# A change to a kernel

A Trainium2 kernel in Tile. Each change is traced through the code before it is run; then its result is given, and at the end why.

## The inputs

From the reference program:

~~~python
D_MODEL = 1024
BATCH = 1
SEQ = 128
DEPTH = 1
DEC_BATCH = 1
DEC_SEQ = 512
PAST_LEN = 128
GRID_W = 64
D_HYENA = 1024
N_HEADS = 16
HEAD_DIM = 64
D_ATTN = N_HEADS * HEAD_DIM
WIN_ROWS_MAX = 8
WIN_COLS = 16
FILTER_EMB = 33
FILTER_BANDS = (FILTER_EMB - 1) // 2
FILTER_HIDDEN = 64
DECAY_TARGET = 1e-2
FAST_DECAY_PCT = 0.3
SLOW_DECAY_PCT = 1.5
MIN_DECAY = math.log(DECAY_TARGET) / SLOW_DECAY_PCT
MAX_DECAY = math.log(DECAY_TARGET) / FAST_DECAY_PCT
DECAY_SHIFT = 0.05
LN_EPS = 1e-5
ALPHA = (2.0 * DEPTH) ** 0.25
BETA = (8.0 * DEPTH) ** -0.25
D_IN = 4 * D_HYENA + 4 * D_ATTN + 2 * D_MODEL
NEG_INF = -1e30
kernel_name = "hyena_natten_gated_deepnorm_step"
_drawn_inputs = setup_inputs
def setup_inputs(seed: int = 0) -> dict:
    key = jax.random.key(seed)
    ks = jax.random.split(key, 24)
    def nrm(k, shape, s):
        return jax.random.normal(k, shape, jnp.float32) * s
    return {
        "x_prompt": nrm(ks[0], (BATCH, SEQ, D_MODEL), 1.0),
        "x_sample": nrm(ks[1], (DEC_BATCH, DEC_SEQ, D_MODEL), 1.0),
        "c": nrm(ks[2], (DEC_BATCH, D_MODEL), 1.0),
        "cache_k": nrm(ks[3], (DEC_BATCH, DEPTH, PAST_LEN, N_HEADS, HEAD_DIM), 1.0),
        "cache_v": nrm(ks[4], (DEC_BATCH, DEPTH, PAST_LEN, N_HEADS, HEAD_DIM), 1.0),
        "c_ctx": nrm(ks[5], (D_MODEL,), 1.0),
        "w_ada": nrm(ks[6], (DEPTH, D_MODEL, 3 * D_MODEL), 0.5 * D_MODEL ** -0.5),
        "b_ada": nrm(ks[7], (DEPTH, 3 * D_MODEL), 0.02),
        "w_in": nrm(ks[8], (DEPTH, D_MODEL, D_IN), D_MODEL ** -0.5),
        "conv_w": nrm(ks[9], (DEPTH, 3, 3 * D_HYENA), 0.5),
        "conv_b": nrm(ks[10], (DEPTH, 3 * D_HYENA), 0.02),
        "filt_w1": nrm(ks[11], (DEPTH, FILTER_EMB, FILTER_HIDDEN), FILTER_EMB ** -0.5),
        "filt_b1": nrm(ks[12], (DEPTH, FILTER_HIDDEN), 0.1),
        "filt_w2": nrm(ks[13], (DEPTH, FILTER_HIDDEN, FILTER_HIDDEN), FILTER_HIDDEN ** -0.5),
        "filt_b2": nrm(ks[14], (DEPTH, FILTER_HIDDEN), 0.1),
        "filt_w3": nrm(ks[15], (DEPTH, FILTER_HIDDEN, 2 * D_HYENA), 0.1 * FILTER_HIDDEN ** -0.5),
        "filt_freq": 1.0 + nrm(ks[16], (DEPTH, 2, FILTER_HIDDEN), 0.1),
        "hyena_d": nrm(ks[17], (DEPTH, D_HYENA), 0.5),
        "rpb": nrm(ks[18], (DEPTH, N_HEADS, 2 * WIN_ROWS_MAX - 1, 2 * WIN_COLS - 1), 0.1),
        "w_bh": nrm(ks[19], (DEPTH, D_HYENA, D_MODEL), BETA * D_HYENA ** -0.5),
        "w_ba": nrm(ks[20], (DEPTH, D_ATTN, D_MODEL), BETA * D_ATTN ** -0.5),
        "w_out": nrm(ks[21], (DEPTH, D_MODEL, D_MODEL), BETA * D_MODEL ** -0.5),
        "ln_g": 1.0 + nrm(ks[22], (DEPTH, D_MODEL), 0.01),
        "ln_b": nrm(ks[23], (DEPTH, D_MODEL), 0.01),
    }
def setup_inputs(seed=0):
    import zlib
    import numpy as np
    out = dict(_drawn_inputs(seed))
    spreads = {}
    factors = {'c': 2.863,
     'cache_k': 8.0,
     'cache_v': 8.0,
     'conv_w': 3.017,
     'conv_b': 8.0,
     'filt_w1': 4.364,
     'filt_b1': 8.0,
     'filt_w2': 4.569,
     'filt_b2': 8.0,
     'filt_w3': 4.2,
     'filt_freq': 8.0,
     'hyena_d': 4.01,
     'rpb': 8.0,
     'w_bh': 3.058,
     'w_ba': 4.928,
     'w_out': 2.879,
     'ln_g': 5.65,
     'ln_b': 5.817}
    for name, (base, spread) in spreads.items():
        noise = np.random.default_rng([zlib.crc32(name.encode()), seed]).standard_normal(out[name].shape)
        drawn = base * np.exp(spread * noise) if base else spread * noise
        out[name] = __import__('jax').numpy.asarray(drawn.astype(out[name].dtype))
    for name, factor in factors.items():
        out[name] = (out[name] * factor).astype(out[name].dtype)
    return out
~~~

## The kernel

This version passes the check below. Parts that the changes do not touch are left out, as marked.

~~~python
import math
from contextlib import ExitStack
import numpy as np
import concourse.bass as bass
import concourse.tile as tile
from concourse import mybir
from concourse._compat import with_exitstack
F32 = mybir.dt.float32
F32R = mybir.dt.float32r
AF = mybir.ActivationFunctionType
ALU = mybir.AluOpType
PSUM = bass.MemoryType.PSUM
D = 1024
LP = 128
LS = 512
NK = 8
NT = 640
# ... lines 18 to 27 left out
T_Q, T_K, T_V, T_GA, T_MH, T_MA, T_BH, T_BA, T_WO = 32, 40, 48, 56, 64, 72, 80, 88, 96
# ... lines 29 to 37 left out
def tile_hyena_natten_step(ctx: ExitStack, tc: tile.TileContext, a, o):
    nc = tc.nc
    P = 128
    def f(ap):
        return ap.bitcast(F32)
# ... lines 43 to 46 left out
    pinned = [True]
    last = []
    def load_to(dst, src):
        ins = nc.sync.dma_start(dst, src)
        last[:] = [ins]
        if pinned[0]:
            tc.keep_in_program_order(ins)
    def weave(main, side, n_main, n_side):
        done, taken = 0, 0
        for _ in main:
            done += 1
            while taken * n_main < done * n_side:
                if next(side, StopIteration) is StopIteration:
                    break
                taken += 1
        for _ in side:
            pass
    def now(gen):
        while True:
            try:
                next(gen)
# ... lines 68 to 70 left out
    const = left.enter_context(tc.tile_pool(name="const", bufs=1))
    wp = left.enter_context(tc.tile_pool(name="wp", bufs=2))
    yhp = left.enter_context(tc.tile_pool(name="yhp", bufs=1))
    hp = right.enter_context(tc.tile_pool(name="hp", bufs=1, side="right"))
# ... lines 75 to 83 left out
    def row(pool, tag, name, dt=F32, bufs=NK + 1, n=NT):
        return pool.tile([P, NT + 4 if tag == "yh" else NT], dt, tag=tag, bufs=bufs, name=name)[:, :n]
    out = {"x0": {}}
    dram = ctx.enter_context(tc.tile_pool(name="dram", bufs=1, space=bass.MemoryType.DRAM))
    yh_d, ya_d, mh_d, ma_d, yu_d = (dram.tile([NK, P, NT], F32, tag=t, name=t) for t in ("yh_d", "ya_d", "mh_d", "ma_d", "yu_d"))
    v_d = dram.tile([4, P, 1280], F32, tag="v_d", name="v_d")
    tok_d = dram.tile([16, P, NT], F32, tag="tok_d", name="tok_d")
    def load_pack(i):
        pack = const.tile([P, sum(n for _, n in PACKS[i])], F32, tag=f"pack{i}", name=f"pack{i}")
        load_to(pack[:], a[f"pack{i}"])
# ... lines 94 to 99 left out
    bss = const.tile([P, 2, NK], F32, tag="bss", name="bss")
    class Rows:
        def __init__(self, tag, name):
            self.most = hp.tile([P, NK - 2, NT], F32R, tag=tag, name=name)
# ... lines 104 to 110 left out
    st = const.tile([P, NK, 32], F32, tag="st", name="st")
    early, raws, banks = {}, {}, {}
    def wraw(i):
        raws[i] = wp.tile([P, 1024], F32, tag="raw", name=f"raw{i}")
        load_to(raws[i][:], a["wall"][i])
    def wtile(i, eng=None, dst=None, width=P):
        if i in early:
            return early.pop(i)
        if i not in raws:
            wraw(i)
        if dst is None:
            wh = wp.tile([P, 1024], F32R, tag="wh", name=f"wh{i}")
            wl = wp.tile([P, 1024], F32R, tag="wl", bufs=3, name=f"wl{i}")
            dst = [wh[:]], [wl[:]]
        raw, n = raws.pop(i), 1024 // len(dst[0])
        if eng == "dma":
            (wh,), (wl,) = dst
            nc.scalar.activation(wl, raw[:], AF.Copy, scale=-1.0)
            nc.gpsimd.dma_start(wl, a["wall"][i], accum_op=ALU.add)
            nc.scalar.activation(wh, raw[:], AF.Copy)
        else:
            for j, (wh, wl) in enumerate(zip(*dst)):
                split(wh, wl, raw[:, n * j : n * j + n], eng)
        return [[w[c // n][:, c % n : c % n + width] for c in range(0, 1024, width)] for w in dst]
# ... lines 135 to 138 left out
    def bank(i, ps_pair=None):
        return ps_pair or [acc(f"mm{i}_{hf}") for hf in range(2)]
    def accumulate(ps, w, k, xh, xl, lead=(0, 1, 2)):
        passes = (w[0], xh), (w[0], xl), (w[1], xh)
        for i in lead:
            wt, x = passes[i]
            for hf in range(2):
                nc.tensor.matmul(
                    ps[hf][:, :HALF], wt[k], x[:, hf * HALF : (hf + 1) * HALF],
                    start=(i == 0 and k == 0), stop=(i == lead[2] and k == NK - 1), skip_group_check=True,
                )
    def proj(i, xh=None, xl=None, eng=None, dst=None):
        if i in banks:
            return banks.pop(i)
        w = wtile(i, eng, dst)
        ps = bank(i)
        for k in range(NK):
            accumulate(ps, w, k, xh[k] if xh else hH[:, k], xl[k] if xl else hL[:, k])
            if k < NK - 1:
# ... lines 158 to 165 left out
    def temp(tag, name, bufs=1):
# ... lines 167 to 192 left out
    def hidden_layers():
        hf1 = temp("u", "hf1", 4)[:64]
        yield from sin_layer(64, out["fs1"], out["fw1"][:33], out["zemb"], hf1)
        hf2 = temp("minus", "hf2")[:]
        yield from sin_layer(P, out["fs2"], out["fw2"][:64], hf1, hf2)
# ... lines 198 to 200 left out
    def ada(ch, ps, raw):
        load_to(raw, a["wada"][ch])
        for t in range(2):
            for j in range(4):
                kt = 4 * t + j
                nc.tensor.matmul(
                    ps[32 * j : 32 * j + 32, :], st[:, kt, :], raw[:, P * kt : P * kt + P],
                    start=(t == 0), stop=(t == 1), skip_group_check=True, tile_position=(0, 32 * j),
                )
    def prologue():
# ... lines 211 to 216 left out
        def work(items, ps):
            for item in items.split():
                if item[0] == "w":
                    for _ in range(int(item[1:])):
                        nc.tensor.matmul(ps[:, 256:], hid[:, :P], hid[:, :256], start=True, stop=True, skip_group_check=True)
                else:
                    i, j = int(item[0]), int(item[1])
                    accumulate(banks[i], early[i], j, hH[:, j], hL[:, j], lead=(0, 1, 2) if j < 1 else (0, 2, 1))
        def begin(i, dst=None, ps_pair=None):
            early[i] = wtile(i, dst=dst)
            banks[i] = bank(i, ps_pair)
        def step(n):
            for _ in range(n):
                next(filt, None)
        th0 = const.tile([P, 2 * NK], F32, tag="th0", name="th0")
# ... lines 232 to 238 left out
        nc.vector.tensor_copy(bss[:, 0], out["bss"][:, :NK])
        nc.vector.tensor_scalar_add(bss[:, 1], out["bss"][:, NK:], 1.0)
        for k in range(NK):
# ... lines 242 to 246 left out
            row_ = hwa.tile([P, 2 * P], F32, tag="fb", bufs=2, name=f"row{k}")
            nc.scalar.activation(row_[:], psa[:, : 2 * P], AF.Copy)
            step(layers[k][0])
            xt = row(yhp, "yh", f"xt{k}")
            load_to(xt[:], a["xT"][:, k])
            if k == 0:
                load_pack(1)
                out["zemb"] = temp("u", "zemb", 4)[:33]
                load_to(out["zemb"], a["zemb"])
# ... lines 256 to 281 left out
            elif k == 1:
                w1 = [row(yhp, "yh", f"w1_{i}", F32R)[:, :512] for i in range(4)]
                begin(1, (w1[:2], w1[2:]), (aux("mm1lo"), aux("mm1hi")))
            elif k == 7:
                w9 = hw.tile([P, 2, 1024], F32R, tag="X", name="w9")
                early[9] = wtile(9, dst=([w9[:, 0]], [w9[:, 1]]))
                load_filter(0)
                out["dft"] = hw.tile([P, 2560], F32, tag="F", name="draw")
                for i in range(2):
                    load_to(out["dft"][:, i * 1280 : i * 1280 + 1280], a["dft"][:, i * 1280 : i * 1280 + 1280])
# ... lines 292 to 298 left out
    def dft_consts():
        raw = out["dft"]
        for i in range(4):
            cs = slice(i * 640, i * 640 + 640)
            for ins in split(dftH[:].rearrange("p a b c d -> p (a b c d)")[:, cs], dftL[:].rearrange("p a b c d -> p (a b c d)")[:, cs], raw[:, cs]):
# ... lines 304 to 310 left out
    def load_decay(q, cls):
        pre[q, cls] = hwa.tile([P, 256], F32, tag="dec", bufs=2, name=f"dec{q}_{cls}")
        load_to(pre[q, cls][:], a["decay"][:, q, cls])
    def load_filter(q):
        pre[q] = hwa.tile([P, 512], F32, tag="sd", bufs=2, name=f"w3_{q}")
        load_to(pre[q][:], a["fw3"][:, q])
        load_decay(q, 0)
        load_decay(q, 2)
    def filter_spectrum(q):
# ... lines 320 to 336 left out
        def src(cls):
            ps = aux(f"fl{q}_{cls}")
# ... lines 339 to 344 left out
            sd = hwa.tile([P, 2, 256], F32, tag="fb", bufs=2, name=f"sd{q}_{cls}")
            nc.vector.tensor_tensor(sd[:], two(ps[:]), dec[:].unsqueeze(1).to_broadcast([P, 2, 256]), op=ALU.mult)
            sh = hw.tile([P, 2, 256], F32R, tag="shl", bufs=4, name=f"sh{q}_{cls}")
            sl = hw.tile([P, 2, 256], F32R, tag="shl", bufs=4, name=f"sl{q}_{cls}")
# ... lines 349 to 393 left out
    for i in range(2):
# ... lines 395 to 398 left out
        zss.append(zs)
# ... lines 400 to 408 left out
    def conv_tile(i, dst):
        lo, hi = yield from proj(i, eng="dma")
# ... lines 411 to 425 left out
    def gate_tile(i, dst, eng=None):
        ps = yield from proj(i, eng=eng)
# ... lines 428 to 430 left out
    def quarter_head(q):
        us = []
        out[f"u{q}"] = us
        for i in range(2):
# ... lines 435 to 437 left out
            yield from conv_tile(n, u)
            yield
            yield from conv_tile(8 + n, x1)
            nc.vector.tensor_tensor(u[:, :NG], u[:, :NG], x1[:, :NG], op=ALU.mult)
            us.append(u)
            yield
    half_done = set()
    def gate_conv(n):
        if n in half_done:
            y = row(yhp, "yh", f"yu{n}")
            product_in_blocks(y, out["x0"].pop(n), out[f"u{n // 2}"][n % 2])
            nc.gpsimd.dma_start(yu_d[n], y)
        half_done.add(n)
    def quarter_tail(q):
        for i in range(2):
            n = 2 * q + i
            out["x0"][n] = row(yhp, "yh", f"x0_{n}", n=NG + 1)
            yield from conv_tile(16 + n, out["x0"][n])
            gate_conv(n)
            yield
    def long_conv(q):
        us, F, ident = out[f"u{q}"], out[f"F{q}"], out["ident"]
        def src(cls):
            ps = aux(f"ut{q}_{cls}")
# ... lines 462 to 464 left out
            uh = hw.tile([P, 256], F32R, tag="uhl", bufs=4, name=f"uh{q}_{cls}")
            ul = hw.tile([P, 256], F32R, tag="uhl", bufs=4, name=f"ul{q}_{cls}")
# ... lines 467 to 509 left out
    def long_conv_back(q):
# ... lines 511 to 529 left out
        for g, rs_ in enumerate(((0, 2), (1, 3), (4,))):
            pb = aux(f"yb{q}_{g}")
            dst = ye[:, 2 * g : 2 * g + 2] if g < 2 else yp[:]
            for i, r in enumerate(rs_):
                s = pq[:, r : r + 6 : 5] if r < 4 else R[:, 4:10:5]
                ph = hw.tile([P, 2, 256], F32R, tag="shl", bufs=4, name=f"ph{q}_{r}")
                pl = hw.tile([P, 2, 256], F32R, tag="shl", bufs=4, name=f"pl{q}_{r}")
# ... lines 537 to 563 left out
    def values(m, home=None):
        w = [wtile(T_V + 2 * m + i, "dma", width=256) for i in range(2)]
        ps = [acc(f"v{m}_{i}") for i in range(2)]
        def passes(k):
            wh, wl = w[k // 4][0][k % 4], w[k // 4][1][k % 4]
            return ((hH, wh, k == 0, False), (hL, wh, False, False), (hH, wl, False, k == NK - 1))
# ... lines 570 to 587 left out
        if home is None:
            v = out[f"v{m}"] = slot(m, "v", f"v{m}")
            for c, p in ((0, parts[0]), (512, parts[1]), (1024, pe[:, :256])):
                nc.scalar.activation(v[:, c : c + p.shape[-1]], p, AF.Copy)
        else:
            for i, p in enumerate(parts):
                v = hwa.tile([P, NG + 1], F32, tag="cv", bufs=2, name=f"v{m}_{i}")
# ... lines 595 to 604 left out
    def reload_values(m):
        out[f"v{m}"] = slot(m, "v", f"v{m}")
        load_to(out[f"v{m}"][:], v_d[m])
    N_VALUES = 11
    N_CONV, N_BACK = 10, 9
    SUMS = ("t2", "t3", "t1", "t4")
    def token_sums(r):
# ... lines 612 to 616 left out
        a_, b_ = (two(row(yhp, "yh", f"ts{r}{i}")) for i in range(2))
        def keep(name, t):
            at_ = 4 * SUMS.index(name) + 2 * r
            hi, lo = (row(yhp, "yh", f"{name}{r}{i}", F32R) for i in range(2))
            split(two(hi), two(lo), t)
            for i, x in enumerate((hi, lo)):
                nc.gpsimd.dma_start(tok_d[at_ + i], f(x))
# ... lines 624 to 628 left out
        keep("t1", b_)
# ... lines 630 to 643 left out
    def braid(x, y):
        gens = [x, y]
        while gens:
            for g in list(gens):
                if next(g, StopIteration) is StopIteration:
# ... lines 649 to 651 left out
    def chain(*gens):
        for g in gens:
            yield from g
    with tc.manual_schedule(engines={mybir.EngineType.PE, mybir.EngineType.DVE, mybir.EngineType.Activation}):
        prologue()
    tc.keep_in_program_order(last[0])
    head = quarter_head(0)
    next(head)
    dft_consts()
    weave(head, filter_spectrum(0), 2 + NK, N_FILTER)
    pinned[0] = False
    sums = chain(token_sums(0), token_sums(1))
    def along(main, side, every):
        for i, _ in enumerate(main):
            if i % every == 0:
                next(side, None)
            yield
    for q in range(3):
        weave(along(chain(quarter_head(q + 1), quarter_tail(q), values((2, 3, 1)[q], v_d)), sums, 6),
              chain(long_conv(q), braid(long_conv_back(q), filter_spectrum(q + 1))), 6 * NK + N_VALUES, N_CONV + N_BACK + N_FILTER)
    ident = out["ident"]
    def rows(h):
        return slice(64 * h, 64 * h + 64)
    def blk(b, n):
        return slice(LP + 64 * b, LP + 64 * (b + n))
    PS_ = slice(PC, PC + LP)
    SLOT = dict(q=NT, ql=NT, k=896, kl=896, v=5 * 256)
    def slot(j, tag, name, dt=F32):
        pool = out["slots_l" if j % 2 == 0 else "slots_q" if tag[0] == "q" else "slots_r"]
        return pool.tile([P, SLOT[tag]], dt, tag=tag, name=name)
    def whole(t):
        return t
    def heads_of(t):
        return two(t)[:, :, :P]
    def at_once(fn):
        fn()
    def q_half(j, hf, src, then=at_once):
        if f"q{j}" not in out:
            out[f"q{j}"], out[f"ql{j}"] = [slot(j, t, f"{t}{j}", F32R) for t in ("q", "ql")]
        q, ql = out[f"q{j}"], out[f"ql{j}"]
        parts = (
            ((slice(256, 576), slice(0, HALF)),) if hf else
            ((slice(0, 128), slice(0, 128)), (slice(128, 256), slice(192, 320)), (slice(576, NT), B7))
        )
        for cs, ss in parts:
            nc.scalar.activation(q[:, cs], src[:, ss], AF.Copy, scale=0.125)
        def lows():
            for cs, ss in parts:
                nc.vector.scalar_tensor_tensor(ql[:, cs], src[:, ss], 0.125, f(q[:, cs]), op0=ALU.mult, op1=ALU.subtract)
        then(lows)
    def queries(j):
        for hf, p in enumerate((yield from proj(T_Q + j, eng="dma"))):
            q_half(j, hf, p[:, :HALF])
        yield
    def cached_keys(j):
        raw = out[f"ck{j}"] = const.tile([P, 196], F32, tag="pack1", name=f"ck{j}")[:, :P]
        load_to(raw, a["ck"][j])
    def k_half(j, hf, src, sign=1.0, then=at_once):
        if f"k{j}" not in out:
            out[f"k{j}"], out[f"kl{j}"] = [slot(j, t, f"{t}{j}", F32R) for t in ("k", "kl")]
        k, kl = out[f"k{j}"], out[f"kl{j}"]
        parts = (
            ((slice(128, 192), whole, src[:, :64]), (slice(320, 832), heads_of, two(src[:, 64:HALF]))) if hf else
            ((slice(704, 768), whole, src[:, B7]), (slice(0, 128), whole, src[:, B01]), (KP, whole, src[:, PS_]))
        )
        for cs, shape, x in parts:
            nc.scalar.activation(shape(k[:, cs]), x, AF.Copy, scale=sign)
        if not hf:
            kp = const.tile([P, P], F32, tag="kp", name=f"kp{j}")[:]
            nc.scalar.activation(kp, src[:, PS_], AF.Copy, scale=sign)
            nc.sync.dma_start(o["new_kT"][j], kp)
            raw = out[f"ck{j}"]
            nc.scalar.activation(heads_of(k[:, 192:704]), raw.unsqueeze(1).to_broadcast([P, 2, P]), AF.Copy)
        def lows():
            for cs, shape, x in parts:
                nc.vector.scalar_tensor_tensor(shape(kl[:, cs]), x, sign, f(shape(k[:, cs])), op0=ALU.mult, op1=ALU.subtract)
            if not hf:
                for cs in (slice(192, 320), slice(448, 576)):
                    nc.vector.tensor_tensor(kl[:, cs], raw, f(k[:, cs]), op=ALU.subtract)
        then(lows)
    def keys(j):
        cached_keys(j)
        for hf, p in enumerate((yield from proj(T_K + j, eng="dma"))):
            k_half(j, hf, p[:, :HALF])
        yield
# ... lines 737 to 779 stand in the diff
                edges[b, h] = at.tile([P, 384], F32, tag=f"edge{b}{h}", name=f"edge{b}{h}")
                nc.gpsimd.memset(edges[b, h][:, c : c + 64], 0.0)
        yield
    at = sp = tp = None
    queue, time = [], [0]
    spare = []
    def scratch():
        for t in (hH, hL):
            for k in range(2):
                load_to(f(t[:, k, HALF:]), f(t[:, 2 + k, :HALF]))
        for tag in ("hHp", "hLp"):
            t = hp.tile([P, 2, NT], F32, tag=tag, name=f"spare_{tag}")
            spare.extend(t[:, k, c] for k in range(2) for c in CS)
    def later(fn, n=1):
        queue.append((time[0] + n, fn))
    def tick():
        time[0] += 1
        due = [fn for t, fn in queue if t <= time[0]]
        queue[:] = [x for x in queue if x[0] > time[0]]
        for fn in due:
            fn()
    def drain():
        while queue:
            tick()
    tok = {t: [[], []] for t in SUMS}
    def bias_tile(hd):
        tm = at.tile([P, 1024], F32, tag="tm", bufs=4, name=f"tm{hd}")
        load_to(tm[:], a["bias"][hd])
        return tm
    def score(dst, j, qs, ks):
        q, ql, k, kl = (out[f"{t}{j}"] for t in ("q", "ql", "k", "kl"))
        for i, (x, y) in enumerate(((q, k), (ql, k), (q, kl))):
            for h in range(2):
                nc.tensor.matmul(dst[h], x[rows(h), qs], y[rows(h), ks], start=i == 0, stop=i == 2, skip_group_check=True)
    def scores(j, b, s):
        lo, hi = KWIN[b]
        score([t[:, : hi - lo] for t in s], j, blk(2 * b, 2), slice(lo, hi))
    LIVE = (slice(64, 384), slice(0, 384), slice(0, 384), slice(0, 320))
    def probs(ns, ss):
        sm = at.tile([P, 3, 6], F32, tag="sm", bufs=3, name=f"sm{ns[0]}")
        todo = []
        for i, n in enumerate(ns):
            j, b = divmod(n, 4)
            lo, hi = TWIN[b]
            ps = [
                edges[b, h] if b in (0, 3) else at.tile([P, 384], F32, tag="p", bufs=4, name=f"p{j}_{h}_{b}") for h in range(2)
            ]
            head[j][b] = ps
            todo += [(ps[h][:, LIVE[b]], ss[n][h][:, : hi - lo], head[j]["tm"][h][:, lo:hi], 2 * i + h) for h in range(2)]
        j, b = divmod(ns[0], 4)
        pp = at.tile([P, 2, P], F32, tag="pp", bufs=2, name=f"pp{j}") if b == 0 else None
        head[j].setdefault("pp", pp)
        def reduced(part):
            def run():
                for pv, s_, t_, c in part:
                    nc.vector.tensor_tensor_reduce(
                        pv, s_, t_, -1.0, 3.0e38, ALU.add, ALU.min, accum_out=sm[:, 0, c : c + 1]
                    )
            return run
        def powers(part):
            def run():
                for pv, _, _, c in part:
                    nc.scalar.activation(
                        pv, pv, AF.Exp, scale=-1.0, bias=sm[:, 0, c : c + 1], accum_out=sm[:, 1, c : c + 1]
                    )
            return run
        def prompt(stage):
            def run():
                for h in range(2):
                    s_, c = ss[ns[0]][h][:, 384:512], 4 + h
                    if stage == 0:
                        nc.vector.tensor_reduce(sm[:, 0, c : c + 1], s_, axis=mybir.AxisListType.X, op=ALU.max, negate=True)
                    else:
                        nc.scalar.activation(
                            pp[:, h], s_, AF.Exp, scale=1.0, bias=sm[:, 0, c : c + 1], accum_out=sm[:, 1, c : c + 1]
                        )
            return run
        def scaled():
            n = 6 if b == 0 else 4
            nc.vector.reciprocal(sm[:, 2, :n], sm[:, 1, :n])
            for pv, _, _, c in todo:
# ... lines 861 to 877 left out
    def transposed(j, b, ps, pp, delay):
# ... lines 879 to 881 left out
        for h in range(2):
            pt = aux(f"pt{j}_{h}_{b}")
            for i, (_, c) in enumerate(CHUNKS[b]):
# ... lines 885 to 887 left out
            ptS = at.tile([P, 512], F32, tag="pts", bufs=4, name=f"pts{j}_{h}_{b}")
            copied(ptS, pt, 384 if pp is None else 512)
            res.append(ptS)
        return res
    def pvm(dst, lhs, rhs, start, stop):
        nc.tensor.matmul(dst, lhs, rhs, start=start, stop=stop, skip_group_check=True)
    head = {}
    def block_scores(n, s):
        j, b = divmod(n, 4)
        if b == 0:
            cv = at.tile([P, P], F32, tag="cacheV", bufs=2, name=f"cv{j}")
            load_to(cv[:], a["cv"][:, j * P : j * P + P])
            head[j] = dict(cv=cv, tm=biases.pop(j))
            score([t[:, 384:512] for t in s], j, slice(0, LP), KP)
        scores(j, b, s)
    def val(j, t, h):
        c = 256 * t + P * (j % 2) + 64 * h
        return out[f"v{j // 2}"][:, c : c + 64]
    def gated(j, o_, *spans):
        def run():
            yo = tp.tile([P, P], F32, tag="yo", bufs=3, name=f"yo{j}")
            c0 = 0
            for cols in spans:
                n = cols.stop - cols.start
                nc.vector.tensor_tensor(yo[:, c0 : c0 + n], out[f"sg{j}"][:, cols], o_[:, c0 : c0 + n], op=ALU.mult)
                (nc.scalar if j == 7 else nc.sync).dma_start(ya_d[j][:, cols], yo[:, c0 : c0 + n])
                c0 += n
        later(run, 3)
    def block_values(n, o_):
        j, b = divmod(n, 4)
        for i, (t, _) in enumerate(CHUNKS[b]):
            for h in range(2):
                lhs = head[j]["cv"][:, rows(h)] if t is None else val(j, t, h)
                pvm(o_[rows(h)], lhs, head[j]["t", b][h][:, i * P : i * P + P], i == 0, i == 2)
        gated(j, o_, *((slice(192 + P * b, 320 + P * b),) if b < 3 else (slice(576, NT), B7)))
    def prompt_values(j, o_):
        for h in range(2):
            pvm(o_[rows(h)], val(j, 0, h), head[j]["t", 2][h][:, 384:], True, True)
        gated(j, o_, PS_)
    def tiled(i):
        ns = [n for n in (2 * i, 2 * i + 1) if n < 4 * NK]
        ss = {n: [aux(f"s{n}_{h}") for h in range(2)] for n in ns} or {0: [aux(f"ov{i}_{h}") for h in range(2)]}
        spare = [t[:, 384:] for n, pair in ss.items() if n % 4 or not ns for t in pair]
        for n in ns:
            block_scores(n, ss[n])
        for n in (2 * i - 4, 2 * i - 3):
            if n >= 0:
                block_values(n, spare.pop(0))
        j, b = divmod(2 * i - 4, 4)
        if b == 2 and j >= 0:
            if not spare:
                spare.append(aux(f"op{j}")[:, 384:])
            prompt_values(j, spare.pop(0))
            del head[j]
        if ns:
            probs(ns, ss)
            if ns[0] % 4 == 0 and ns[0] // 4 + 1 < NK:
                biases[ns[0] // 4 + 1] = [bias_tile(2 * (ns[0] // 4) + 2 + h) for h in range(2)]
    def turned(i):
        for n in (2 * i - 2, 2 * i - 1):
            j, b = divmod(n, 4)
            st_ = head[j]
            st_["t", b] = transposed(j, b, st_[b], st_["pp"] if b == 2 else None, 1 + n % 2)
    def attend(j):
        for i in range(2 * j, 2 * j + 2 if j < 7 else 2 * j + 4):
            tiled(i)
            yield
            if 0 < i < 17:
                turned(i)
                yield
    N_ATT = 4
    def gate_a(j):
        out[f"sg{j}"] = sg = at.tile([P, NT], F32, tag="sg", bufs=2, name=f"sg{j}")
        yield from gate_tile(T_GA + j, sg[:], "dma")
        yield
    def operand(name):
        if name in tok:
            return lambda i, k: tok[name][i][k // 2][:, HALF * (k % 2) : HALF * (k % 2) + HALF]
        i0, j = int(name[1]) - 1, int(name[2]) - 1
        if name == "b11":
            return lambda i, k: (hH, hL)[i][:, k % 2, CS[k // 2]]
        return lambda i, k: (hH, hL)[i][:, 4 * i0 + k, CS[j]]
    ORDER = ("b11", "t2", "t3", "t1", "b21", "t4", "b22")
    RING = ("wl", "wl", "wh", "wl", "wh")
# ... lines 972 to 986 stand in the diff
        nc.gpsimd.dma_start(s2, wall[i1][:, :512], accum_op=ALU.add)
        nc.gpsimd.dma_start(s3, wall[i1][:, 512:], accum_op=ALU.add)
        sums_[p] = [a11, None, s2, s3, a12, a22, None]
    def sum1(p):
        s_ = sums_[p]
        s_[1] = s_[6] = sp.tile([P, 512], F32, tag="s", bufs=3, name=f"s1_{p}")[:]
        nc.vector.tensor_tensor(s_[1], s_[2], s_[5], op=ALU.add)
    def sum6(p):
        s_ = sums_[p]
        nc.vector.tensor_tensor(s_[6], s_[4], s_[6], op=ALU.add)
    def high(g):
        if g < 7 * len(pairs):
            tag = RING[g % 5]
            made[g] = wp.tile([P, 2, 512], F32R, tag=tag, bufs=2 if tag == "wh" else 3, name=f"wb{g}")
            nc.scalar.activation(made[g][:, 0], sums_[g // 7][g % 7], AF.Copy)
    def low(g):
        if g < 7 * len(pairs):
            nc.vector.tensor_tensor(made[g][:, 1], sums_[g // 7][g % 7], f(made[g][:, 0]), op=ALU.subtract)
    def ring(name, *ids):
        n = rings[name] = rings.get(name, -1) + 1
        return spare[ids[n % len(ids)]]
    def new_c():
        return ring("c", 1, 2, 3, 4)
    def pair_tile(p, use):
        ps = {}
        def post(j, dst):
            if j == 0:
                ps["u"] = ring("u", 0)
                nc.scalar.activation(ps["u"], dst, AF.Copy)
            elif j == 1:
                nc.vector.tensor_tensor(ps["u"], ps["u"], dst, op=ALU.subtract)
            elif j == 4:
                use(0, 0, dst)
            else:
                c = ps["c"] = ps["c"] if j == 3 else new_c()
                nc.vector.tensor_tensor(c, dst, c if j == 3 else ps["u"], op=ALU.add)
                if j != 2:
                    later(lambda: use(*{3: (1, 1), 5: (1, 0), 6: (0, 1)}[j], c))
        for j in range(7):
            g = 7 * p + j
            if j < 4:
                ps["xyvz"[j]] = acc(f"sp{p}_{j}")[:, :HALF]
            dst, x = ps["xyvzxvz"[j]], operand(ORDER[j])
            for k in range(4):
                wh, wl = (made[g][:, i, P * k : P * k + P] for i in range(2))
                for i, (wk, xi) in enumerate(((wh, 0), (wh, 1), (wl, 0))):
                    nc.tensor.matmul(
                        dst, wk, x(xi, k), start=j < 4 and k == 0 and i == 0, stop=k == 3 and i == 2, skip_group_check=True,
                    )
                if k == 1:
                    tick()
                    t = g + AHEAD + 1
                    if t < 7 * len(pairs) and t % 7 in (1, 6):
                        (sum1 if t % 7 == 1 else sum6)(t // 7)
                    for t in (g + AHEAD - 1, g + AHEAD) if g == 0 else (g + AHEAD,):
                        high(t)
                        if t < AHEAD:
                            low(t)
                    yield
            tick()
            low(g + AHEAD)
            later(lambda j=j, dst=dst: post(j, dst))
            if j == 3:
                load_pair(p + 2)
            yield
    def queries_keys(p, j):
        cached_keys(j)
        return pair_tile(p, lambda i, hf, src: k_half(j, hf, src, -1.0, later) if i else q_half(j, hf, src, later))
    def gates_a(p, j):
        def use(i, hf, src):
            if f"sg{j + i}" not in out:
                out[f"sg{j + i}"] = at.tile([P, NT], F32, tag="sg", bufs=2, name=f"sg{j + i}")
            sg = out[f"sg{j + i}"][:, CS[hf]]
            nc.scalar.activation(sg, src, AF.Tanh, scale=0.5)
            later(lambda: gate(sg, src, SIGN[i]))
        return pair_tile(p, use)
    def mix(p, m):
        dst, n0 = mh_d if m < 4 else ma_d, 2 * (m % 4)
        def use(i, hf, src):
            th = new_c() if hf == i == 0 else src
            nc.scalar.activation(th, src, AF.Tanh, scale=0.5 * SIGN[i])
            nc.scalar.dma_start(dst[n0 + i][:, CS[hf]], th)
        return pair_tile(p, use)
    def gates_h(p, m):
        yu = {}
        def fetch(i, hf):
            yu[i, hf] = ring("yu", 6, 7, 8)
            load_to(yu[i, hf], yu_d[2 * m + i][:, CS[hf]])
        def use(i, hf, src):
            th, y = spare[5], new_c() if hf == i == 0 else src
            nc.scalar.activation(th, src, AF.Tanh, scale=0.5)
            def rest():
                nc.vector.scalar_tensor_tensor(y, th, SIGN[i], src, op0=ALU.add, op1=ALU.mult)
                nc.vector.tensor_tensor(y, y, yu[i, hf], op=ALU.mult)
                nc.gpsimd.dma_start(yh_d[2 * m + i][:, CS[hf]], y)
                if (i, hf) == (1, 1):
                    fetch(0, 1)
            later(rest)
        for i, hf in ((1, 1), (0, 0), (1, 0)):
            fetch(i, hf)
        return pair_tile(p, use)
    N_PAIR = 14
    HEADS = ("h0 m0", "q2 h1 m1", "q3 m2 a2", "q4 h2 m3", "q5 m4 a4", "q6 h3 m5", "q7 a6", "m6 m7")
    MAKE = dict(a=gates_a, h=gates_h, q=queries_keys, m=mix)
    def tiles_of(item):
        n = int(item[1:])
        return {
            "a": (T_GA + n, T_GA + n + 1), "h": (24 + 2 * n, 25 + 2 * n), "q": (T_Q + n, T_K + n),
            "m": ((T_MH if n < 4 else T_MA) + 2 * (n % 4), (T_MH if n < 4 else T_MA) + 2 * (n % 4) + 1),
        }[item[0]]
# ... lines 1097 to 1102 stand in the diff
        return row(yhp, "yh", f"yhs{i}", F32R)[:] if i < 13 else row(tp, "tr", f"yhs{i}", F32R, 4)[:]
    yhH, yhL, yraw = [], [], {}
    def yh_raw(n):
        if n not in (4, 5):
            if n % 2 == 0:
                out["stage"] = slot(0, "v", f"yhraw{n}")
            yraw[n] = out["stage"][:, NT * (n % 2) : NT * (n % 2) + NT]
        else:
            yraw[n] = slot(1, ("q", "ql")[n % 2], f"yhraw{n}")[:]
        load_to(yraw[n], yh_d[n])
    def yh_split(n):
        yhH.append(yh_home(2 * n))
# ... lines 1115 to 1127 stand in the diff
            for _ in mains(j):
                done += 1
                while taken * n_main < done * n_side:
                    if next(side, StopIteration) is StopIteration:
                        break
                    taken += 1
            for _ in side:
                drain()
        drain()
    ac.close()
    pinned[0] = True
    for n in range(2):
        yh_raw(n)
        yh_split(n)
    wraw(T_BH)
    yh_raw(2)
    yh_raw(3)
    wraw(T_BH + 1)
    for n in range(4, 6):
        yh_raw(n)
    for n in range(2, NK):
        yh_split(n)
        if n in (3, 4):
            yh_raw(n + 3)
    mp = tail.enter_context(tc.tile_pool(name="mp", bufs=1, side="right"))
    lp = left.enter_context(tc.tile_pool(name="lp", bufs=1))
    yaHs, yaLs = (Rows(t, f"ya_{t}") for t in ("hH", "hL"))
    yaH, yaL = ([t[:, n] for n in range(NK)] for t in (yaHs, yaLs))
    gbc = lp.tile([P, 2, D], F32, tag="gbc", name="gbc")
    def gate_rows():
        for k in range(NK):
            raw = slot(k % 2, "v", f"gate{k}")[:, :D]
            load_to(raw, a["wgate"][k])
            yield
            for c in range(2):
                s_ = st[:, k, c : c + 1]
                if k == 0:
                    ins = nc.vector.tensor_scalar_mul(gbc[:, c], raw, s_)
                else:
                    ins = nc.vector.scalar_tensor_tensor(gbc[:, c], raw, s_, gbc[:, c], op0=ALU.mult, op1=ALU.add)
                if c == 0:
                    tc.keep_in_program_order(ins)
    wo = {}
    def wo_row(t, i, n):
        return lp.tile([P, D], F32R, tag=f"{t}{i}", name=f"{t}{i}_{n}")[:]
    def out_weight(k):
        raw = wp.tile([P, D], F32, tag="raw", name=f"wo{k}")
        load_to(raw[:], a["wall"][T_WO + k])
        if k < 4:
            wh, wl = (wo_row(t, k, T_WO + k) for t in ("woh", "wol"))
        else:
            if k < 6:
                wh = slot(k - 4, "v", f"woh{k}", F32R)[:, :D]
            else:
                wh = wp.tile([P, D], F32R, tag="wh", name=f"woh{k}")[:]
            if k == 5:
                wl = wp.tile([P, D], F32R, tag="raw", name="wol5")[:]
            else:
                wl = wp.tile([P, D], F32R, tag="wl", bufs=3, name=f"wol{k}")[:]
        wo[k] = wh, wl
        split(wh, wl, raw[:])
    def mixed(src, n, tag, bufs):
        th = row(mp, tag, f"{tag}{n}", bufs=bufs)
        load_to(th[:], src[n])
        return th
    side = gate_rows()
    mhs = []
    for n in range(NK):
        ps = now(proj(T_BH + n, yhH, yhL, dst=[[wo_row(t, 0, T_BH + n)] for t in ("woh", "wol")] if n == 2 else None))
        wraw(T_BH + n + 2)
        th = mixed(mh_d, n, "mh", NK)
        mhs.append(th)
        for p, cs in zip(ps, CS):
            gate(th[:, cs], p)
        raw = slot(1, ("q", "ql")[n % 2], f"yaraw{n}")
        load_to(raw[:], ya_d[n])
        split(yaH[n], yaL[n], raw[:])
        next(side, None)
    mH, mL = yhH, yhL
    eps = lp.tile([P, 1], F32, tag="eps", name="eps")
    nc.gpsimd.memset(eps[:], LN_EPS)
    def gate_bias():
        quarter = lp.tile([P, 1], F32R, tag="quarter", name="quarter")
        nc.scalar.activation(quarter[:], eps[:], AF.Copy, scale=0.0, bias=0.25)
        b0 = wp.tile([P, D], F32, tag="raw", name="b0")
        load_to(b0[:], a["rows"][0:1].to_broadcast([P, D]))
# ... lines 1214 to 1216 left out
                gt = out["slots_r"].tile([P, 2, 384], F32R, tag="kl" if (c0 // 384 + c) % 2 else "k", name="gt")
# ... lines 1218 to 1223 left out
    for n in range(NK):
        ps = now(proj(T_BA + n, yaH, yaL))
        if n < NK - 2:
# ... lines 1227 to 1232 left out
        next(side, None)
# ... lines 1234 to 1242 left out
    def out_tile(t, split_cols):
        c0 = PC if t == 0 else SC + (t - 1) * P
        if split_cols:
            po = [aux(f"out{t}_{i}") for i in range(len(split_cols))]
            parts = [[(po[i][:, : n], c, n)] for i, (c, n) in enumerate(split_cols)]
        else:
            parts = [[(acc(f"out{t}_{hf}")[:], hf * 512, 512) for hf in range(2)]]
# ... lines 1250 to 1261 left out
    def norm_tile(t, ps, last):
        x = fin.tile([P, D], F32, tag="x", bufs=2, name=f"x{t}")
        load_to(x[:], a["xB"][t])
# ... lines 1265 to 1293 left out
    for i in range(2):
        load_to(bc[:, i], a["rows"][i + 1 : i + 2].to_broadcast([P, D]))
# ... lines 1296 to 1298 left out
def _host_constants():
    f32 = np.float32
    zs, decs = [], []
    for L in (LS, LP):
# ... lines 1303 to 1312 left out
        else:
            zs.append(z)
            decs.append(dec)
# ... lines 1316 to 1342 left out
def _layout(inp):
# ... lines 1344 to 1350 left out
    wall = np.concatenate(
# ... lines 1352 to 1377 left out
    out = dict(
# ... lines 1379 to 1382 left out
        wall=wall, convw=convw, hyd=g["hyena_d"][0].reshape(8, 128).T,
# ... lines 1384 to 1388 left out
def _packed(arrays):
    for i, parts in enumerate(PACKS):
        pack, c0 = np.zeros((128, sum(n for _, n in parts)), np.float32), 0
        for name, n in parts:
            v = arrays.pop(name)
# ... lines 1394 to 1398 left out
def kernel(**inputs):
    import concourse.bacc as _bacc
    from concourse.bass_utils import run_bass_kernel_spmd as _run
# ... lines 1402 to 1414 left out
~~~

## The check

Each version is built for the chip and then run in the instruction-level simulator with its race detector on. The run must end, and the outputs must be finite and agree with the reference within bounds. A version can fail by a data race, a semaphore race, a deadlock, NaN or inf, wrong values, a read of memory that it has not written, or a refusal by the build. The simulator fills memory that was never written with NaN and refuses most reads of bytes that still belong to an earlier tile. Tile gives a tile its slot at its first write; tiles of one tag take their slots in the order in which the code first writes them, while other ready work may be reordered; a deadlock over slots is found when the kernel is built.

## Change 1, to the kernel above

~~~diff
--- before.py
+++ after.py
@@ -737,43 +737,45 @@
     def hand_over():
         yield from quarter_tail(3)
         hwa_stack.close()
+        load_sums(0, SUMS[:3])
         out["slots_l"] = left.enter_context(tc.tile_pool(name="slots_l", bufs=1))
         out["slots_q"] = left.enter_context(tc.tile_pool(name="slots_q", bufs=1))
         yield from chain(values(0), queries(0), keys(0))
         out["slots_r"] = left.enter_context(tc.tile_pool(name="slots_r", bufs=1))
-        yield from chain(queries(1), keys(1))
-        reload_values(1)
+        yield from queries(1)
+        last_keys = keys(1)
+        yield next(last_keys)
         wraw(T_GA)
         wraw(T_GA + 1)
-        load_pair(0)
+        yield from last_keys
+        early[T_GA] = wtile(T_GA, "dma")
+    def first_gates():
+        early[T_GA + 1] = wtile(T_GA + 1)
         yield from gate_a(0)
-        load_pair(1)
         for g in range(AHEAD - 1):
             if g == 1:
                 sum1(0)
             high(g)
             low(g)
         yield from gate_a(1)
-        scratch()
     tail = ctx.enter_context(ExitStack())
     ac = ctx.enter_context(ExitStack())
     edges, biases = {}, {}
+    homes = []
+    def load_sums(r, names):
+        for name in names:
+            for i in range(2):
+                pool, tag, bufs = homes.pop(0) if r else (yhp, "yh", NK + 1)
+                t = row(pool, tag, f"{name}_{r}{i}", F32R, bufs)
+                tok[name][i].append(t)
+                load_to(f(t), tok_d[4 * SUMS.index(name) + 2 * r + i])
     def attention_setup():
         nonlocal at, sp, tp
         hy.close()
         sp = ac.enter_context(tc.tile_pool(name="sp", bufs=1, side="right"))
         tp = left.enter_context(tc.tile_pool(name="tp", bufs=1))
-        homes = iter([(tp, "tr", 4)] * 4 + [(sp, "tr", 3)] * 3 + [(yhp, "yh", NK + 1)])
+        homes[:] = [(sp, "tr", 3)] * 3 + [(tp, "tr", 4)] * 4 + [(yhp, "yh", NK + 1)]
         at = ac.enter_context(tc.tile_pool(name="at", bufs=1, side="right"))
-        for name in SUMS:
-            if name == "t1":
-                biases[0] = [bias_tile(h) for h in range(2)]
-            for r in range(2):
-                for i in range(2):
-                    pool, tag, bufs = (yhp, "yh", NK + 1) if r == 0 else next(homes)
-                    t = row(pool, tag, f"{name}_{r}{i}", F32R, bufs)
-                    tok[name][i].append(t)
-                    load_to(f(t), tok_d[4 * SUMS.index(name) + 2 * r + i])
         spare.append(sp.tile([P, HALF], F32, tag="yu", name="yu")[:])
         for b, c in ((0, 0), (3, 320)):
             for h in range(2):
@@ -972,15 +974,19 @@
     SIGN = (1.0, -1.0)
     AHEAD = 4
     made, sums_, rings = {}, {}, {}
+    def load_a(p):
+        raws["a", p] = wp.tile([P, 1024], F32, tag="raw", name=f"ra{p}")
+        load_to(raws["a", p][:], a["wall"][pairs[p][0]])
     def load_pair(p):
-        if p >= len(pairs):
-            return
+        if p < len(pairs):
+            load_a(p)
+            load_b(p)
+    def load_b(p):
         i0, i1 = pairs[p]
         wall = a["wall"]
-        ra = wp.tile([P, 1024], F32, tag="raw", name=f"ra{p}")
+        ra = raws.pop(("a", p))
         rb = sp.tile([P, 1024], F32, tag="rb", bufs=2, name=f"rb{p}")
         s2 = sp.tile([P, 512], F32, tag="s", bufs=3, name=f"s2_{p}")[:]
-        load_to(ra[:], wall[i0])
         load_to(rb[:], wall[i1])
         load_to(s2, wall[i0][:, :512])
         a11, a12, s3, a22 = (r[:, 512 * h : 512 * h + 512] for r in (ra, rb) for h in range(2))
@@ -1097,6 +1103,17 @@
     items = [item for h in HEADS for item in h.split()]
     pairs = [tiles_of(item) for item in items]
     weave(hand_over(), chain(long_conv(3), long_conv_back(3), attention_setup()), 4 * NK + N_VALUES, N_CONV + N_BACK + 1)
+    raws["a", 0] = slot(1, "v", "ra0")
+    load_to(raws["a", 0][:, :1024], a["wall"][pairs[0][0]])
+    load_b(0)
+    load_sums(1, SUMS[:2])
+    biases[0] = [bias_tile(h) for h in range(2)]
+    load_sums(1, SUMS[2:3])
+    load_sums(0, SUMS[3:])
+    load_sums(1, SUMS[3:])
+    pinned[0] = True
+    load_pair(1)
+    pinned[0] = False
     def yh_home(i):
         if i < 4:
             return slot(0, ("q", "ql", "k", "kl")[i], f"yhs{i}", F32R)[:, :NT]
@@ -1115,13 +1132,16 @@
         yhL.append(yh_home(2 * n + 1))
         split(yhH[n], yhL[n], yraw[n])
     def mains(j):
-        if j in (3, 5):
+        if j in (1, 3, 5):
             reload_values((j + 1) // 2)
         p = sum(len(h.split()) for h in HEADS[:j])
         for item in HEADS[j].split():
             yield from MAKE[item[0]](p, int(item[1:]))
             p += 1
     with tc.manual_schedule(engines={mybir.EngineType.PE, mybir.EngineType.DVE, mybir.EngineType.Activation}):
+        for _ in first_gates():
+            pass
+        scratch()
         for j in range(8):
             side, n_main, n_side = attend(j), N_PAIR * len(HEADS[j].split()), N_ATT if j < 7 else N_ATT + 3
             done = taken = 0
~~~

### Trace

1. The hunks in order.
- `hand_over`: adds `load_sums(0, SUMS[:3])` (tag `yh`, 9 slots). It splits `keys(1)` around `wraw(T_GA)` and `wraw(T_GA + 1)` (tag `raw`, 2 slots), and adds `early[T_GA]` (tags `wh`, `wl`). `reload_values(1)`, both `load_pair` calls and `scratch()` leave.
- New `first_gates`: `early[T_GA + 1]`, `gate_a(0)`, `sum1/high/low`, `gate_a(1)`.
- `load_sums` is split out of `attention_setup`. `homes` is reordered over `sp`/`tp` tag `tr` and `yh`.
- `load_pair` is split into `load_a` (tag `raw`) and `load_b` (tags `rb`, `s`).
- After the weave: `ra0` goes into `slot(1, "v")`, followed by `load_b(0)`, the remaining sums, the biases and a pinned `load_pair(1)`.
- `mains` reloads values at j=1 as well. `first_gates()` and `scratch()` move inside the second `manual_schedule`.

2. Are the token sums indexed and written correctly? `tok[name][i]` needs r=0 first, then r=1. t2, t3 and t1 get r=0 in `hand_over` and r=1 after the weave. t4 gets `load_sums(0, SUMS[3:])` and then `load_sums(1, SUMS[3:])`. `homes` holds 3+4+1 = 8 entries and is popped 4+2+2 = 8 times. t2 takes sp, sp; t3 takes sp, tp; t1 takes tp, tp; t4 takes tp, yh. Each `tr` tag is filled exactly to its bufs. `tok_d` is written by `token_sums`, which is driven inside the q loop, before `hand_over` starts.

3. Does tag `yh` overflow? The final occupancy is 8 tiles with r=0 plus one with r=1, so 9 of 9, as before. Six of them now come right after `quarter_tail(3)`. At that point `x0_6` and `x0_7` are live. `quarter_tail(3)` yields about 16 of 43 times against 20 side steps, so it ends near side step 7, and `long_conv_back(3)` has not started. `gate_conv(6)` and `gate_conv(7)` therefore took their first call. The second call allocates `yu6`, then `yu7`. The count is 6 + 2 + `yu6` = 9. `yu6` and `x0_6` are released once `product_in_blocks` and the `yu_d` store finish, and `yu7` then gets a slot. The count fits with no slot to spare. Whether `long_conv_back` holds other `yh` rows lies in left-out lines. The choice of `SUMS[:3]` matches the 9-slot limit exactly.

4. Is `ra0` in `slot(1, "v")` legal in shape? The tile is [128, 1280] f32 in `slots_r`, which `hand_over` opens earlier. The DMA writes `[:, :1024]`. `load_b` slices `r[:, 512*h : 512*h+512]` for h = 0, 1, so it reads columns 0..1023 only. Columns 1024..1279 are never read under the name `ra0`.

5. Does `reload_values(1)` at `mains(1)` come in time, and is its slot free? `val(j)` reads `v{j // 2}`, so `v1` serves heads 2 and 3. `block_values` runs for n = 2i−4 and 2i−3. Head 2 starts at n=8, which is i=6, in `attend(3)`. The reload is written at `mains(1)`, well ahead of that. The one-slot tag `v` in `slots_r` is held by `ra0` until pair 0's operands a11 and a12 are consumed. `high(g)` and `low(g)` read `sums_[0][0]` at g=0 in `first_gates`. They read `sums_[0][4]` at g=4, in `pair_tile(0)` at j=0. `sum6(0)` reads a12 at t = g+5 = 6, so g=1. All of these lie in `mains(0)`, and the later allocation waits only on earlier code.

6. Tag `raw`, traced by hand. Before `last_keys`, both slots are released in turn. `next(last_keys)` runs `cached_keys(1)` and `wtile(T_K + 1, "dma")`, whose two ACT copies read raw49, then the k=0 matmuls. raw56 takes the other slot. raw57 waits for raw49's copies, which were written earlier. `early[T_GA]` pops raw56 and reads it on ACT, in code before `load_pair(1)`. After the weave, `ra1` needs a `raw` slot while raw57 is still live. It gets raw56's slot, whose readers precede it. raw57 is consumed at the top of `first_gates` by `wtile(T_GA + 1)`. Both `gate_a` calls hit `if i in early: return early.pop(i)` and load nothing further. `load_pair(2)` at pair 0, j=3, takes raw57's freed slot. At most two tiles are ever live.

7. Tags `wh` (2 slots) and `wl` (3 slots). wh49 is live during `keys(1)`. wh56 is allocated after `yield from last_keys` and takes the slot of wh41, which is free. wh57 takes wh49's slot, whose matmuls are earlier. Then come `gate_a(0)`, g=0 and g=1 (RING `wl`, `wl`), and g=2 (`wh`). For `wl`, the live tiles are wl56 and wl57, wb0 takes the third slot, and wb1 takes wl56's slot after the `gate_a(0)` matmuls. wb2 takes wh56's slot in the same way. ACT order under the manual schedule is: copy for 57, `gate_a(0)` evacuation, `high(0..2)`, `gate_a(1)` evacuation. PE runs `gate_a(0)` before anything that needs wb0..wb2. No wait points backward against a queue.

8. Tags `rb` (2 slots) and `s` (3 slots). The order of first writes is now rb0, s2_0, rb1, s2_1, then s1_0 from `sum1(0)`. That is the same order as the old `load_pair(0)`, `load_pair(1)`, `sum1(0)`, giving 3 of 3 on `s`. `sum1(0)` reads `s_[2]` and `s_[5]`, both written by `load_b(0)`. `sp` and `at` exist because the weave drains `attention_setup` before these lines run. Lines 987–988 accumulate onto s2 and s3. Whatever pre-scaling stands between is outside the printed diff and unchanged in order.

9. Can the pinned `load_pair(1)` block the SP queue? Its three loads wait for raw56's release, a free `rb` slot and a free `s` slot. raw56's readers are the `wtile(T_GA, "dma")` copies. Those depend on the raw56 load and on the wh/wl slots from step 7, none of which depends on a later load. `rb` and `s` wait for the pool space that `hy.close()` frees, which depends on `long_conv_back(3)`, earlier code. The exact reach of `keep_in_program_order` is a builder matter that the Trainium skill does not say.

10. Does `scratch()` still follow the last full `proj` reader of hH and hL? It overwrites `t[:, k, HALF:]` for k = 0, 1 and takes over tags `hHp` and `hLp`. The last full `proj` readers are `gate_a(0)` and `gate_a(1)`, and the call stands directly after `for _ in first_gates(): pass`. Tile orders the overwrite after those matmuls. `spare` gets `yu` at index 0 from `attention_setup` and indices 1..8 from `scratch()`, the same order as before, since `scratch()` ended `hand_over`. `biases[0]` is set before `block_scores(0)` pops it.

11. The weave constant `4 * NK + N_VALUES` only paces the interleave. The trailing `for _ in side: pass` drains what is left. Space does not grow, because only existing tags are reused.

12. No certain fault was found. The riskiest item is a slot deadlock on `yh` at 9 of 9, with `yu6` taking the last slot. It is closed by `load_sums(0, SUMS[:3])` holding t4 back, and it depends on left-out lines not adding another `yh` row. Next come the pinned `ra1` load, closed by `early[T_GA] = wtile(T_GA, "dma")` freeing raw56, and the `v` slot, closed by step 5. The forecast is a pass, with deadlock at build as the residual risk.

Verdict before the run: it passes the check (chance of passing: 73 in 100).

### Result

The version passed the check.

## Why change 1 passed

A near version deadlocked:

~~~text
DeadlockException: Deadlock detected!
Tile spare_hLp_4485 (needed by I-4487, InstDMACopy from kernel.py::50) is waiting for a slot of tag 'hLp' of pool 'hp' (bufs=1); all of that tag's slots are held by hLp_88.
Tile v2_6088 (needed by I-6089, InstDMACopy from kernel.py::50) is waiting for a slot of tag 'v' of pool 'slots_l' (bufs=1); all of that tag's slots are held by v0_3903.
Tile raw41_4233 (needed by I-4234, InstDMACopy from kernel.py::50) is waiting for a slot of tag 'raw' of pool 'wp' (bufs=2); all of that tag's slots are held by raw56_4227, raw57_4229.
[cut]
~~~

From that version to this one:

~~~diff
--- before.py
+++ after.py
@@ -744,7 +744,9 @@
         out["slots_r"] = left.enter_context(tc.tile_pool(name="slots_r", bufs=1))
         yield from queries(1)
+        last_keys = keys(1)
+        yield next(last_keys)
         wraw(T_GA)
         wraw(T_GA + 1)
-        yield from keys(1)
+        yield from last_keys
         early[T_GA] = wtile(T_GA, "dma")
     def first_gates():
~~~

The tightest place is tag `raw` of pool `wp`, which has two slots. The line that keeps it right is `yield next(last_keys)`. It runs `wtile(T_K + 1, "dma")` first, so raw41 is loaded and its copies into wl41 and wh41 are written before `wraw(T_GA)` and `wraw(T_GA + 1)`. raw56 takes the other slot. raw57 waits only for those earlier copies.

The near version called both `wraw` before `keys(1)`. Its message shows the outcome: raw41_4233 waits while raw56_4227 and raw57_4229 hold both slots. The readers of those two tiles are `wtile(T_GA, "dma")` and `wtile(T_GA + 1)`, which write wh56 and wh57. By the check's rule, tiles of one tag are first written in code order, so both come after wh41, and wh41 needs raw41. That closes the cycle. The message names the holders; the link through `wh` comes from the code.

The waits of spare_hLp_4485 and v2_6088 are likely downstream: they need the `keys(1)` and `gate_a` matmuls, or attention, to finish. The message is cut.

The kernel before the change had the same two `wraw` calls. There they stood after `chain(queries(1), keys(1))`, so raw41 had already been read in code order. A chip run: not run.

The trace in hindsight. Step 6 decided it: raw57 waits only for copies written earlier. Step 12 ranked `yh` as the riskiest place and did not name `next(last_keys)`.

False steps:
- Step 6, "raw49": `T_K + 1` is 41, so raw41.
- Step 7, "wh49 is live" and "wh49's slot": wh41.
- Step 7, "takes the slot of wh41": wh33, from `queries(1)`.
- Step 5, "All of these lie in `mains(0)`": the g=0 reads lie in `first_gates`.
- Step 8, "Whatever pre-scaling stands between is outside the printed diff": nothing stands between; the hunk ends at line 986, and lines 987 and 988 follow it in the printed kernel.

Steps 2 (`sums` finished before `hand_over`) and 3 (yield count, other `yh` rows) rested on left-out lines; step 9 left pinning open. The pass settles the `yh` count and the pinned `load_pair(1)` for the build and simulator.

To carry over. When prefetches into a slot-limited tag are moved earlier, list the tag's tiles in code order and check that each new allocation can take a slot whose readers do not depend on it. Follow those readers through the other tags they write, since each tag's tiles are first written in code order.
